# A change to a kernel

A Trainium2 kernel in raw Bass. Each change is traced through the code before it is run; then its result is given, and at the end why.

## The inputs

From the reference program:

~~~python
D_MODEL = 1024
BATCH = 1
SEQ = 512
DEPTH = 2
DEC_BATCH = 8
DEC_SEQ = 8
PAST_LEN = 4096
PAGE_SIZE = 128
N_AB = (DEPTH + 1) // 2
N_C = DEPTH // 2
D_A = D_MODEL // 2
POOL_WINDOWS = (2, 4, 8, 16)
N_POOL_GROUPS = len(POOL_WINDOWS)
POOL_GROUP = D_A // N_POOL_GROUPS
POOL_BUF = max(POOL_WINDOWS) - 1
D_B = D_MODEL // 2
CONV_K = 31
CONV_BUF = CONV_K - 1
D_C = D_MODEL
H_C = 8
CHUNK = 128
D_FF = 2816
FFN_K = 3
FFN_BUF = FFN_K - 1
EPS = 1e-6
kernel_name = "pool_conv_sgu_hybrid_step"
_drawn_inputs = setup_inputs
def setup_inputs(seed: int = 0) -> dict:
    key = jax.random.key(seed)
    ks = jax.random.split(key, 32)
    f32 = jnp.float32
    def nrm(k, shape, scale):
        return jax.random.normal(k, shape, f32) * scale
    return {
        "x_prompt": nrm(ks[0], (BATCH, SEQ, D_MODEL), 1.0),
        "x_sample": nrm(ks[1], (DEC_BATCH, DEC_SEQ, D_MODEL), 1.0),
        "state_pool": nrm(ks[2], (N_AB, DEC_BATCH, POOL_BUF, D_A), 1.0),
        "state_conv": nrm(ks[3], (N_AB, DEC_BATCH, CONV_BUF, D_B), 0.5),
        "state_ffn": nrm(ks[4], (DEPTH, DEC_BATCH, FFN_BUF, 2 * D_FF), 1.0),
        "mix_norm": 1.0 + nrm(ks[5], (DEPTH, D_MODEL), 0.02),
        "w_in_ab": nrm(ks[6], (N_AB, D_MODEL, D_A + 2 * D_B), D_MODEL ** -0.5),
        "pool_w": nrm(ks[7], (N_AB, N_POOL_GROUPS, POOL_GROUP, POOL_GROUP), POOL_GROUP ** -0.5),
        "pool_scale": 0.5 + nrm(ks[8], (N_AB, D_A), 0.05),
        "conv_w": nrm(ks[9], (N_AB, CONV_K, D_B), CONV_K ** -0.5),
        "conv_b": nrm(ks[10], (N_AB, D_B), 0.02),
        "conv_norm_g": 1.0 + nrm(ks[11], (N_AB, D_B), 0.02),
        "conv_norm_b": nrm(ks[12], (N_AB, D_B), 0.02),
        "w_out_ab": nrm(ks[13], (N_AB, D_A + D_B, D_MODEL), (D_A + D_B) ** -0.5),
        "w_in_c": nrm(ks[14], (N_C, D_MODEL, 2 * D_C), D_MODEL ** -0.5),
        "sgu_norm_g": 1.0 + nrm(ks[15], (N_C, D_C), 0.02),
        "sgu_norm_b": nrm(ks[16], (N_C, D_C), 0.02),
        "sgu_w": nrm(ks[17], (N_C, H_C, CHUNK, CHUNK), 0.5 * CHUNK ** -0.5),
        "sgu_bias": 1.0 + nrm(ks[18], (N_C, H_C, CHUNK), 0.1),
        "w_out_c": nrm(ks[19], (N_C, D_C, D_MODEL), D_C ** -0.5),
        "ffn_norm": 1.0 + nrm(ks[20], (DEPTH, D_MODEL), 0.02),
        "w_up": nrm(ks[21], (DEPTH, D_MODEL, 2 * D_FF), D_MODEL ** -0.5),
        "ffn_conv_w": nrm(ks[22], (DEPTH, FFN_K, 2 * D_FF), FFN_K ** -0.5),
        "ffn_conv_b": nrm(ks[23], (DEPTH, 2 * D_FF), 0.02),
        "w_down": nrm(ks[24], (DEPTH, D_FF, D_MODEL), D_FF ** -0.5),
        "final_norm": 1.0 + nrm(ks[25], (D_MODEL,), 0.02),
    }
def setup_inputs(seed=0):
    import zlib
    import numpy as np
    out = dict(_drawn_inputs(seed))
    spreads = {}
    factors = {'conv_b': 3.019,
     'conv_norm_g': 5.11,
     'conv_norm_b': 6.106,
     'sgu_norm_g': 23.207,
     'sgu_norm_b': 23.243,
     'ffn_conv_b': 3.2,
     'final_norm': 22.058,
     'pool_scale': 4.872,
     'ffn_norm': 2.768,
     'sgu_bias': 3.212}
    for name, (base, spread) in spreads.items():
        noise = np.random.default_rng([zlib.crc32(name.encode()), seed]).standard_normal(out[name].shape)
        drawn = base * np.exp(spread * noise) if base else spread * noise
        out[name] = __import__('jax').numpy.asarray(drawn.astype(out[name].dtype))
    for name, factor in factors.items():
        out[name] = (out[name] * factor).astype(out[name].dtype)
    return out
~~~

## The kernel

This version passes the check below. Parts that the changes do not touch are left out, as marked.

~~~python
from contextlib import ExitStack
import concourse.bass as bass
from concourse import mybir
F32 = mybir.dt.float32
F32R = mybir.dt.float32r
ALU = mybir.AluOpType
ACT = mybir.ActivationFunctionType
P = 128
PSUM_BANK = 512
WINDOWS = (2, 4, 8, 16)
def hybrid_trunk(nc, x_prompt, x_sample, state_pool, state_conv, state_ffn, mix_norm, w_in_ab, pool_w,
                 pool_scale, conv_w, conv_b, conv_norm_g, conv_norm_b, w_out_ab, w_in_c, sgu_norm_g,
# ... lines 13 to 15 left out
    _, PR, D = x_prompt.shape
    NS, DS, _ = x_sample.shape
    SM = NS * DS
    T = PR + SM
    HALF = T // 2
    KD = D // P
    DH = D // 2
    KH = DH // P
    DF = w_down.shape[1]
    KF = DF // P
    GROUPS = ((0, 8), (8, 8), (16, KF - 16))
# ... lines 27 to 34 stand in the diff
    EPS = 1e-6
    RT = CH + 1
    U_IN0 = 0
    N_IN0 = 3 * KH
    U_OUT0 = U_IN0 + N_IN0
    U_FFN0 = U_OUT0 + 2 * KD
    N_FFN = 2 * KF + len(GROUPS) * KD
    U_IN1 = U_FFN0 + N_FFN
    U_OUT1 = U_IN1 + 2 * KD
    U_FFN1 = U_OUT1 + KD
    U_FFN = (U_FFN0, U_FFN1)
# ... lines 46 to 53 stand in the diff
    for g, u in zip(POOL_ORDER, POOL_UNIT):
        IN0[u] = g
    assert KH == 4 and not any(u % 4 for u in (U_OUT0, U_FFN0, U_IN1, U_OUT1, U_FFN1, *U_GROUP))
    def tiles_of(u):
        if U_OUT0 <= u < U_FFN0:
            return KH
        for f in U_FFN:
# ... lines 61 to 81 left out
    GL = CB + PR + NS * (CB + DS)
# ... lines 83 to 91 left out
    with ExitStack() as ctx:
        def sb(name, shape, dt=F32):
            return ctx.enter_context(nc.sbuf_tensor(name, shape, dt))
        def sem(name):
            return ctx.enter_context(nc.semaphore(name))
        ctx.enter_context(nc.allow_non_contiguous_dma(reason="small state rows"))
        X = sb("residual", [P, KD, T])
        xh = sb("x_hi", [P, KD, T], F32R)
        xl = sb("x_lo", [P, KD, T], F32R)
        hh = sb("h_hi", [P, KD, T], F32R)
        hl = sb("h_lo", [P, KD, T], F32R)
# ... lines 103 to 106 left out
        state_T = sb("ffn_state_T", [P, 2, NS * FB, 2 * KF])
# ... lines 108 to 110 left out
        sq = sb("squares", [P, 2, T])
        sqacc = sb("squares_sum", [P, T])
        poolw = sb("pool_w_sb", [P, KH, P])
        eps = sb("eps", [P, 1])
        std = sb("std", [P, RT])
# ... lines 116 to 129 left out
        x_rows = cut(0, RT, D)
        conv_o = cut(0, KH, T)
        ag = cut(KH * T, 4, T)
        X1 = RT * D
        par_rows = cut(X1, 6, P)
        pool_rows = cut(X1 + 6 * P, DH)
        conv_rows = cut(X1 + 6 * P + DH, 2, DH)
        pool_tmp = [cut(2 * KH * T, XL), cut(2 * KH * T + XL, XL)]
        D0 = 2 * KH * T + 2 * XL + 2
        d_t = [cut(D0, T), cut(D0 + T, T), sq[:, 0, :], sq[:, 1, :]]
# ... lines 140 to 145 stand in the diff
        out_rows0 = [ag[:, 0, 0:DH], ag[:, 1, 0:DH], pool_tmp[0][:, 0:DH], pool_tmp[1][:, 0:DH]]
        state_rows = cut(XA0 + KH * XL, 2 * NS * FB * 2 * KF // P, P)
        up = cut(0, 2, UL)
        cv = cut(2 * UL, 3, CL)
        F0 = 2 * UL + 3 * CL
        stash = cut(F0, (FB + NS * FB), 2 * KF)
        stash_rows = cut(F0 + (FB + NS * FB) * 2 * KF, 7, P)
        F1 = F0 + (FB + NS * FB) * 2 * KF + 7 * P
        xg = cut(F1, 2, T)
        y_rows = cut(F1 + 2 * T, RT, D)
        V = cut(0, KD, T)
# ... lines 157 to 164 left out
        PS = ctx.enter_context(nc.psum_tensor("psum", [P, 8, PSUM_BANK], F32))
        acc = lambda slot: PS[:, 2 * slot:2 * slot + 2, 0:HALF]
        S0, S1, M0, M1 = 4, 5, 6, 7
        halves = lambda v: v.rearrange("p (a t) -> p a t", a=2)
        smp = lambda v, n=DS: v.rearrange("p (s t) -> p s t", t=n)
        ld_x = [sem(f"ld_x{q}") for q in range(KD // 2)]
        ld_xs, ld_mix = sem("ld_x_samples"), sem("ld_mix_norm")
        ld_p0, ld_par, ld_pw = sem("ld_p0"), sem("ld_par"), sem("ld_pool_w")
        ld_cs, ld_fs, ld_gw, ld_gb = sem("ld_conv_state"), sem("ld_ffn_state"), sem("ld_gate_w"), sem("ld_gate_b")
        raw_ready = [sem("raw_ready0"), sem("raw_ready1")]
        hi_ready, lo_ready, unit_done, acc_free = sem("w_hi_ready"), sem("w_lo_ready"), sem("unit_done"), sem("acc_free")
        const_ready, ident_ready, corr_ready = sem("const_ready"), sem("ident_ready"), sem("corr_ready")
        p0_T, p0_ready, xs_ready, xT = sem("p0_T"), sem("p0_ready"), sem("xs_ready"), sem("x_T")
        setup_T, setup_ready = sem("setup_T"), sem("setup_ready")
        x_ready, xh_ready, xl_ready = sem("x_ready"), sem("xh_ready"), sem("xl_ready")
        sq_ready, sq_added = sem("sq_ready"), sem("sq_added")
        var_mm, std_ready, rinv_ready, diag_ready = sem("var_mm"), sem("std_ready"), sem("rinv_ready"), sem("diag_ready")
        bc_mm, rstd_ready = sem("bc_mm"), sem("rstd_ready")
# ... lines 183 to 194 stand in the diff
        tap0_ready, tap1_ready, tap_ready = sem("tap0_ready"), sem("tap1_ready"), sem("tap_ready")
        silu_ready, h_ready, pad_ready, stash_ready = sem("silu_ready"), sem("h_ready"), sem("pad_ready"), sem("stash_ready")
        stash_T, stash_rows_ready, st_ffn = sem("stash_T"), sem("stash_rows_ready"), sem("st_ffn")
        gw_T, gw_copied, gw_ready = sem("gate_w_T_mm"), sem("gate_w_copied"), sem("gate_w_ready")
        bw_zero, bw_ready = sem("block_w_zero"), sem("block_w_ready")
        vsum = sem("vsum")
        vsq_ready, vsq_added = sem("vsq_ready"), sem("vsq_added")
        vn_ready, va_ready, v_T = sem("vn_ready"), sem("va_ready"), sem("v_T")
        vrow_ready, st_v, z_mm, zb_ready = sem("vrow_ready"), [sem("st_v0"), sem("st_v1")], sem("z_mm"), sem("zb_ready")
        uz_ready = sem("uz_ready")
        y_row_done = sem("y_row_done")
# ... lines 206 to 213 stand in the diff
            return par[:, bass.ds(i + PC[name], 1)]
        @block.sync
        def _(sp):
            def load(slot, u, src, nk):
                if not isinstance(u, int) or u >= 2:
                    sp.wait_ge(lo_ready, u - 1)
                sp.dma_start(w_raw[slot][:, 0:nk * P].rearrange("p (k n) -> p k n", k=nk), src)\
# ... lines 221 to 237 left out
            sp.dma_start(pool_rows[0:NS * PB, :], state_pool.rearrange("l s r d -> (l s r) d")).then_inc(ld_par, 16)
            sp.dma_start(par_rows[0:TAPS * KH, 1, :], conv_w.rearrange("l k (t p) -> (l k t) p", p=P)).then_inc(ld_par, 16)
# ... lines 240 to 283 left out
        def _(pe):
            def products(q, k, r_at, nk, rh, rl, first, final):
                for n, (w, r) in enumerate(((w_hi, rh), (w_hi, rl), (w_lo, rh))):
                    for half in range(2):
                        last = nc.tensor.matmul(PS[:, 2 * (q % 2) + half, 0:HALF], w[q][:, k * P:(k + 1) * P],
                                                r[:, r_at, half * HALF:(half + 1) * HALF],
                                                start=(first and n == 0), stop=(final and n == 2))
                return last
# ... lines 292 to 295 left out
            def unit(q, u, nk, rh, rl, ready=None, base=0, middle=None, r0=0, order=None):
                weights(u)
                order = order or range(nk)
                for at, k in enumerate(order):
                    if ready is not None:
                        pe.wait_ge(ready, base + at + 1)
                    last = products(q, k, r0 + k, nk, rh, rl, at == 0, at == nk - 1)
                    if middle is not None and at == nk // 2:
                        middle()
                last.then_inc(unit_done, 1)
# ... lines 306 to 315 left out
            def row_sums(src, first=True, final=True):
                for r in range(RT):
                    lo = r * P if r < CH else T - P
                    last = nc.tensor.matmul(PS[:, S0, r:r + 1], src[:, lo:lo + P], ones[:, 0:1],
                                            start=(first and r == 0), stop=(final and r == RT - 1),
                                            skip_group_check=True)
                return last
            def spread(r):
                pe.wait_ge(diag_ready, r + 1)
                nc.tensor.matmul(PS[:, M0, 0:PR], ones[:, :], diag[:, 0:CH, :], start=True, stop=True)
                nc.tensor.matmul(PS[:, M1, 0:SM], ones[:, :], diag[:, CH, P - SM:P], start=True, stop=True)\
                    .then_inc(bc_mm, 1)
# ... lines 328 to 340 left out
            def first_products(k):
                for q in range(2):
# ... lines 343 to 345 left out
                    last = products(q, k, k, KD, xh, xl, k == 0, k == KD - 1)
# ... lines 347 to 366 left out
            for c in range(KH):
                last = nc.tensor.transpose(PS[:, S1, c * NS * PB:(c + 1) * NS * PB],
                                           pool_rows[0:NS * PB, c * P:(c + 1) * P], ident[0:NS * PB, 0:NS * PB])
            last.then_inc(setup_T, 1)
            spread(0)
            at = 0
            for b, n in ((1, TAPS * KH), (2, FBLK), (3, FBLK), (4, FBLK), (5, FBLK)):
                last = nc.tensor.transpose(PS[:, S0, at:at + n], par_rows[0:n, b, :], ident[0:n, 0:n])
                at += n
            last.then_inc(setup_T, 1)
            pe.wait_ge(ld_cs, 32)
            pe.wait_ge(rstd_ready, 1)
            pe.wait_ge(p0_ready, 2)
            for b in range(2):
                for c in range(KH):
                    last = nc.tensor.transpose(PS[:, M0 + b, c * 4 * CB:(c + 1) * 4 * CB],
                                               conv_rows[0:4 * CB, b, c * P:(c + 1) * P],
                                               ident[0:4 * CB, 0:4 * CB])
                last.then_inc(setup_T, 1)
            def conv_taps(c):
                pe.wait_ge(glu_ready, 2 * c + 2)
# ... lines 388 to 394 stand in the diff
                    last = nc.tensor.matmul(PS[:, S1, 0:SM], tap_w[:, n, :],
                                            smp(glu[:, c, CB + PR:GL], CB + DS)[:, :, k:k + DS],
                                            start=(n == 0), stop=(n == PE_TAPS - 1))
                last.then_inc(conv_mm, 1)
            def pool_map(n):
                pe.wait_ge(d_ready, n + 1)
                if n == 0:
                    pe.wait_ge(ld_pw, 16)
                    pe.wait_ge(setup_ready, 4)
                else:
                    pe.wait_ge(ya_read, n)
                for half in range(2):
                    last = nc.tensor.matmul(PS[:, M0 + half, 0:HALF], poolw[:, POOL_ORDER[n], :],
                                            d_t[n][:, half * HALF:(half + 1) * HALF], start=True, stop=True)
                last.then_inc(pool_mm, 1)
            def conv_mean(c):
                for half in range(2):
                    last = nc.tensor.matmul(PS[:, M0 + half, 0:HALF], ones[:, :],
                                            conv_o[:, c, half * HALF:(half + 1) * HALF],
                                            start=(c == 0), stop=(c == KH - 1))
                return last
            def in_units(*us):
                for u in us:
# ... lines 418 to 466 stand in the diff
            for c in range(KH):
                last = nc.tensor.transpose(PS[0:SM, M1, c * P:(c + 1) * P], new_glu[:, c, :], ident[:, :])
            last.then_inc(so_T, 1)
            for m in range(1, 6):
                yb_unit(m)
            nb = 2 * NS * FB * 2 * KF // P
            pe.wait_ge(so_rows, 4)
            pe.wait_ge(ld_fs, 16)
            for b in range(nb):
                bank, c = (M0, M1, S1)[b // 4], b % 4
                last = nc.tensor.transpose(PS[:, bank, c * P:(c + 1) * P], state_rows[:, b, :], ident[:, :])
            last.then_inc(fs_T, 1)
# ... lines 479 to 484 left out
            def ffn(layer):
                n = 2 * layer + 1
                r = (2, 5)[layer]
                for g, ((t0, nt), ub) in enumerate(zip(GROUPS, U_GROUP)):
# ... lines 489 to 507 left out
                    if last_group:
# ... lines 509 to 511 left out
                        for b in range(7):
                            n_ = FB * 2 * KF if b == 0 else min(P, (FB + NS * FB) * 2 * KF - at)
                            last = nc.tensor.transpose(PS[0:n_, (M0, M1)[b // 4], (b % 4) * P:(b % 4 + 1) * P],
# ... lines 515 to 572 left out
            for half in range(2):
                last = nc.tensor.matmul(PS[:, S0 + half, 0:HALF], ones[:, :], sq[:, 0, half * HALF:(half + 1) * HALF],
# ... lines 575 to 609 left out
        def _(act):
            act.dma_start(par_rows[0:2 * KD, 0, :], flat(mix_norm)).then_inc(ld_mix, 16)
            act.dma_start(x_rows[0:SM, CH, :], xs_rows).then_inc(ld_xs, 16)
# ... lines 613 to 617 left out
            def split_n(u):
                if u < N_UNITS:
                    split(u % 4, u, u // 2, tiles_of(u))
            def norm_in(n, m, r, gname, gi):
                gain_hi(n, m, gname, gi)
                square(n, m, r)
            def gain_hi(n, m, gname, gi):
                act.wait_ge(*((x_ready, m + 1) if n == 0 else (acc_free, X_FINAL[n] + m + 1)))
                nc.scalar.activation(xh[:, m, :], X[:, m, :], ACT.Identity, bias=0.0,
                                     scale=pcol(gname, gi)).then_inc(xh_ready, 1)
# ... lines 628 to 641 stand in the diff
                act.wait_ge(bc_mm, r + 1)
                nc.scalar.activation(dst[:, 0:PR], PS[:, M0, 0:PR], ACT.Copy)
                nc.scalar.activation(dst[:, PR:T], PS[:, M1, 0:SM], ACT.Copy).then_inc(rstd_ready, 1)
            act.wait_ge(p0_T, 1)
            nc.scalar.activation(par[:, 0:2 * KD], PS[:, 0, 0:2 * KD], ACT.Copy).then_inc(p0_ready, 1)
            act.wait_ge(p0_ready, 1)
            for m in range(KD):
                act.wait_ge(xT, m + 1)
                nc.scalar.activation(X[:, m, PR:T], PS[:, S0 + 2 * (m % 2) + 1, 0:SM], ACT.Copy).then_inc(xs_ready, 1)
# ... lines 651 to 658 left out
            nc.scalar.activation(par[:, 2 * KD:NP0], PS[:, M1, P + 2 * KD:P + NP0], ACT.Copy).then_inc(p0_ready, 1)
            split_n(3)
            act.wait_ge(setup_T, 2)
            nc.scalar.activation(par[:, NP0:NPAR], PS[:, S0, 0:NPAR - NP0], ACT.Copy).then_inc(setup_ready, 1)
            for c in range(KH):
                last = nc.scalar.activation(
                    smp(xa[:, c, PB + PR:XL], PB + DS)[:, :, 0:PB],
                    smp(PS[:, S1, c * NS * PB:(c + 1) * NS * PB], PB), ACT.Copy)
            last.then_inc(setup_ready, 1)
            for b in range(2):
                act.wait_ge(setup_T, 3 + b)
                for c in range(KH):
                    last = nc.scalar.activation(
                        smp(glu[:, c, CB + PR:GL], CB + DS)[:, 4 * b:4 * b + 4, 0:CB],
                        smp(PS[:, M0 + b, c * 4 * CB:(c + 1) * 4 * CB], CB), ACT.Copy)
                last.then_inc(setup_ready, 1)
            def diagonals(c):
                if c:
                    act.wait_ge(conv_mm, c)
                else:
# ... lines 679 to 689 stand in the diff
                nc.scalar.activation(halves(d_t[n]), PS[:, M0:M1 + 1, 0:HALF], ACT.Identity, bias=0.0,
                                     scale=pcol("pool_scale", g)).then_inc(ya_read, 1)
                act.wait_ge(ya_read, n + 1)
                nc.scalar.activation(hh[:, g, :], d_t[n], ACT.Copy).then_inc(ya_hi, 1)
            diagonals(0)
            for u in range(1, N_IN0):
                split_n(u + 3)
                if u == 1:
# ... lines 698 to 719 stand in the diff
                act.dma_start(dst, dst_rows[0:n, :]).then_inc(st_out, 16)
            def conv_square(c):
# ... lines 722 to 745 stand in the diff
                        act.wait_ge(cn_ready, c + 1)
                        nc.scalar.activation(conv_o[:, c, :], conv_o[:, c, :], ACT.Silu, bias=pcol("conv_norm_b", c),
# ... lines 748 to 753 stand in the diff
                    act.wait_ge(so_T, 2)
                    state_rows_out(3, M0, CB, out_rows0[0], conv_prompt[0, 0])
                    state_rows_out(4, M1, SM, out_rows0[1], conv_sample[0, :, CB - DS:CB, :])
                if m == 6:
                    act.wait_ge(fs_T, 1)
                    st = state_T[:, :, :, :].rearrange("p l a b -> p (l a b)")
                    for b, (bank, n) in enumerate(((M0, 4 * P), (M1, 4 * P), (S1, 3 * P))):
# ... lines 761 to 763 left out
            def ffn(layer):
                n = 2 * layer + 1
                r = (2, 5)[layer]
                for g, ((t0, nt), ub) in enumerate(zip(GROUPS, U_GROUP)):
                    u0 = U_FFN[layer] + ub
                    c0 = layer * KF + t0
                    def product_hi(i):
                        act.wait_ge(h_ready, i + (c0 + 1))
                        dst = hh[:, i, :] if isinstance(i, int) else \
# ... lines 773 to 776 left out
                    def step(i, ahead, before=None, start=False):
                        for j in range(2):
# ... lines 779 to 787 left out
                            nc.scalar.activation(cv[:, j, :], up[:, j, 0:CL], ACT.Identity,
                                                 bias=pcol("ffn_conv_b", ti + layer * 2 * KF),
                                                 scale=pcol("ffn_conv_w", ti + layer * FK * 2 * KF)).then_inc(tap0_ready, 1)
# ... lines 791 to 805 left out
                    for m in range(KD):
# ... lines 807 to 820 left out
                        else:
# ... lines 822 to 824 left out
                            nc.scalar.activation(xg[:, m % 2, :], X[:, m, :], ACT.Identity, bias=0.0,
                                                 scale=pcol("final_norm", m)).then_inc(xg_ready, 1)
# ... lines 827 to 829 left out
            def stash_rows_out(layer):
# ... lines 831 to 835 left out
                nc.scalar.activation(sr[:, P:4 * P], PS[:, M0, P:4 * P], ACT.Copy).then_inc(stash_rows_ready, 1)
# ... lines 837 to 847 left out
            def take_y(m):
                act.wait_ge(y_T, m + 1)
                nc.scalar.activation(y_rows[:, 0:CH, m * P:(m + 1) * P],
                                     PS[:, M0, :].rearrange("p (r c) -> p r c", r=CH), ACT.Copy).then_inc(yrow_ready, 1)
                nc.scalar.activation(y_rows[P - SM:P, CH, m * P:(m + 1) * P], PS[P - SM:P, M1, 0:P], ACT.Copy)\
                    .then_inc(yrow_ready, 1)
            ffn(0)
            def v_square(m):
# ... lines 856 to 862 stand in the diff
                nc.scalar.activation(dst, V[:, m, :], ACT.Square).then_inc(vsq_ready, 1)
            split_n(U_IN1 + 3)
            root(3, D)
            take_rstd(3, rstd)
            split_n(U_IN1 + 4)
            act.wait_ge(gw_T, 1)
            act.wait_ge(ld_gb, 16)
            nc.scalar.activation(gate_w_T[:, 0:4, :], PS[:, M0, :].rearrange("p (h i) -> p h i", h=4), ACT.Copy)
            nc.scalar.activation(gate_w_T[:, 4:8, :], PS[:, M1, :].rearrange("p (h i) -> p h i", h=4), ACT.Copy)\
                .then_inc(gw_copied, 1)
            for m in range(2, KD):
                split_n(U_IN1 + m + 3)
                if m == 5:
                    act.wait_ge(gw_ready, 1)
                    act.wait_ge(bw_zero, 1)
                    for s in range(NS):
                        act.dma_start(block_w[s * DS:(s + 1) * DS, :, s * DS:(s + 1) * DS],
                                      gate_w_T[0:DS, :, 0:DS]).then_inc(bw_ready, 16)
            def v_affine(m):
                act.wait_ge(vn_ready, m + 1)
                nc.scalar.activation(V[:, m, :], V[:, m, :], ACT.Identity, bias=pcol("sgu_norm_b", m),
                                     scale=pcol("sgu_norm_g", m)).then_inc(va_ready, 1)
            def v_take(m):
# ... lines 886 to 891 left out
                nc.scalar.activation(v_rows[m % 2][0:SM, CH, :], PS[0:SM, M1, 0:P], ACT.Copy).then_inc(vrow_ready, 1)
                act.wait_ge(vrow_ready, 2 * m + 2)
                act.dma_start(sgu_v_prompt[0, 0, :, m * P:(m + 1) * P], v_rows[m % 2][:, CH - 1, :]).then_inc(st_v[m % 2], 16)
                act.dma_start(sgu_v_sample[0, :, :, m * P:(m + 1) * P].rearrange("s t p -> (s t) p"),
                              v_rows[m % 2][0:SM, CH, :]).then_inc(st_v[m % 2], 16)
# ... lines 897 to 939 left out
        def _(pool):
# ... lines 941 to 954 left out
            def split_n(u):
                if u < N_UNITS:
                    split(u % 4, u, tiles_of(u))
# ... lines 958 to 970 left out
            def windows(n):
                g = POOL_ORDER[n]
                pool.wait_ge(acc_free, U_IN0 + POOL_UNIT[n] + 1)
                if n == 0:
                    pool.wait_ge(corr_ready, sum(WINDOWS) - len(WINDOWS))
                    pool.wait_ge(setup_ready, 4)
                    pool.wait_ge(bc_mm, 1)
                else:
                    pool.wait_ge(d_ready, n)
                nc.gpsimd.tensor_copy(smp(new_x[:, g, :]), smp(xa[:, g, PB + PR:XL], PB + DS)[:, :, PB:])\
                    .then_inc(new_packed, 1)
                src, lo, width = xa[:, g, :], 0, 1
                for level in range(g + 1):
                    dst = pool_tmp[level % 2]
                    lo += width
                    nc.gpsimd.tensor_tensor(dst[:, lo:XL], src[:, lo:XL], src[:, lo - width:XL - width], ALU.add)\
                        .then_inc(win_step, 1)
                    steps[0] += 1
                    pool.wait_ge(win_step, steps[0])
                    src, width = dst, 2 * width
                w = WINDOWS[g]
                c0 = sum(WINDOWS[:g]) - g
                nc.gpsimd.tensor_tensor(src[:, PB:PB + w - 1], src[:, PB:PB + w - 1], corr[:, c0:c0 + w - 1], ALU.mult)\
                    .then_inc(win_step, 1)
                pool.wait_ge(win_step, steps[0] + 1)
                nc.gpsimd.tensor_scalar(src[:, PB:XL], src[:, PB:XL], 1.0 / w, 1.0, ALU.mult, ALU.mult)\
                    .then_inc(win_step, 1)
                steps[0] += 2
                pool.wait_ge(win_step, steps[0])
                nc.gpsimd.tensor_tensor(d_t[n][:, 0:PR], src[:, PB:PB + PR], xa[:, g, PB:PB + PR], ALU.subtract)
                new = lambda v: smp(v[:, PB + PR:XL], PB + DS)[:, :, PB:]
                nc.gpsimd.tensor_tensor(smp(d_t[n][:, PR:T]), new(src), new(xa[:, g, :]), ALU.subtract)\
                    .then_inc(d_ready, 1)
            def pool_lo(n):
                g = POOL_ORDER[n]
# ... lines 1006 to 1023 stand in the diff
            last.then_inc(new_packed, 1)
            for m in range(1, 2 * KD):
                split_n(U_OUT0 + m + 3)
                if m > KD:
                    add_square(1, m - KD)
            pool.wait_ge(st_out, 16 * 4)
            pool.wait_ge(xl_ready, 2 * KD)
            nc.gpsimd.memset(up[:, :, 0:FB], 0.0).then_inc(pads_zero, 1)
            def ffn(layer):
                for g, ((t0, nt), ub) in enumerate(zip(GROUPS, U_GROUP)):
# ... lines 1034 to 1041 left out
                    def step(i, ahead, start=False):
                        for j in range(2):
# ... lines 1044 to 1051 left out
                            dst = stash[:, :, ti:ti + 1] if isinstance(ti, int) else stash[:, :, bass.ds(ti, 1)]
                            nc.gpsimd.tensor_copy(dst[:, 0:FB, :].rearrange("p r o -> p (r o)"), up[:, j, PR:PR + FB])\
                                .then_inc(stash_ready, 1)
                            nc.gpsimd.tensor_copy(
                                dst[:, FB:, :].rearrange("p (s r) o -> p s (r o)", r=FB),
                                smp(up[:, j, FB + PR:UL], FB + DS)[:, :, DS:DS + FB]).then_inc(stash_ready, 1)
                    first = 0
                    if g == 0:
                        for e in range(2):
                            step(e, lambda j: split_n(u0 + 2 * e + j + 3), start=(e == 0))
                        first = 1
# ... lines 1063 to 1113 left out
        def _(dve):
# ... lines 1115 to 1119 left out
            def residual(u, m):
                dve.wait_ge(unit_done, u + 1)
                nc.vector.tensor_tensor(halves(X[:, m, :]), acc(u % 2), halves(X[:, m, :]), ALU.add)\
                    .then_inc(acc_free, 1)
            def factors(r):
# ... lines 1125 to 1127 left out
                if r < 6:
                    for t in range(RT):
                        last = nc.vector.tensor_scalar(diag[:, t, :], ident[:, :], rinv[:, t:t + 1], None, ALU.mult)
                    last.then_inc(diag_ready, 1)
            def scaled(u, dst):
                dve.wait_ge(unit_done, u + 1)
                nc.vector.tensor_tensor(halves(dst), acc(u % 2), halves(rstd[:, :]), ALU.mult).then_inc(acc_free, 1)
# ... lines 1135 to 1143 left out
            for k in range(KD):
                dve.wait_ge(xT, k + 1)
                nc.vector.tensor_copy(X[:, k, 0:PR], PS[:, S0 + 2 * (k % 2), :]).then_inc(x_ready, 1)
# ... lines 1147 to 1150 left out
            dve.wait_ge(rstd_ready, 1)
            def evacuate(u):
                if u in POOL_UNIT:
                    scaled_padded(u % 2, U_IN0 + u, xa[:, IN0[u], :], PB)
                    return
                p = PAIR_UNIT.index(u - u % 2)
                if p >= 2:
                    dve.wait_ge(glu_ready, 2 * p - 2)
                scaled(U_IN0 + u, ag[:, 2 * (p % 2) + u % 2, :])
            def make_glu(c):
                if c == 0:
                    dve.wait_ge(pads_zero, 2)
                    dve.wait_ge(setup_ready, 4)
                a_t, g_t = ag[:, 2 * (c % 2), :], ag[:, 2 * (c % 2) + 1, :]
                dve.wait_ge(sig_ready, c + 1)
                nc.vector.tensor_tensor(glu[:, c, CB:CB + PR], a_t[:, 0:PR], g_t[:, 0:PR], ALU.mult)\
                    .then_inc(glu_ready, 1)
                nc.vector.tensor_tensor(smp(glu[:, c, CB + PR:GL], CB + DS)[:, :, CB:], smp(a_t[:, PR:T]),
                                        smp(g_t[:, PR:T]), ALU.mult).then_inc(glu_ready, 1)
# ... lines 1170 to 1182 stand in the diff
                                                                 op0=ALU.mult, op1=ALU.add)
                        ins.then_inc(conv_step, 1)
                        steps_made[0] += 1
# ... lines 1186 to 1193 stand in the diff
            make_glu(0)
            conv(0, 0)
            evacuate(2)
            conv(0, 1)
# ... lines 1198 to 1237 stand in the diff
                nc.vector.tensor_tensor(conv_o[:, c, :], conv_o[:, c, :], rstd[:, :], ALU.mult).then_inc(cn_ready, 1)
            residual(U_OUT0 + 6, 6)
            for c in range(KH):
                dve.wait_ge(hh_ready, c + 1)
                nc.vector.tensor_tensor(hl[:, KH + c, :], conv_o[:, c, :], hh[:, KH + c, :].bitcast(F32), ALU.subtract)\
                    .then_inc(h_lo_ready, 1)
            residual(U_OUT0 + 7, 7)
            for m in range(KD):
                dve.wait_ge(acc_free, U_OUT0 + m + 1)
                residual(U_OUT0 + KD + m, m)
                x_lo(1, m, "ffn_norm", m)
            def ffn(layer):
                n = 2 * layer + 1
                r = (2, 5)[layer]
                for g, ((t0, nt), ub) in enumerate(zip(GROUPS, U_GROUP)):
                    u0 = U_FFN[layer] + ub
                    c0 = layer * KF + t0
                    def product_lo(i):
# ... lines 1256 to 1262 left out
                        nc.vector.tensor_tensor(smp(lo_[:, PR:T]), smp(cv[:, 2, PR:PR + NS * (FB + DS)], FB + DS)[:, :, FB:],
                                                smp(hi_[:, PR:T].bitcast(F32)), ALU.subtract).then_inc(h_lo_ready, 1)
# ... lines 1265 to 1396 left out
~~~

## The check

Each version is built for the chip and then run in the instruction-level simulator with its race detector on. The run must end, and the outputs must be finite and agree with the reference within bounds. A version can fail by a data race, a semaphore race, a deadlock, NaN or inf, wrong values, a read of memory that it has not written, or a refusal by the build. The simulator fills memory that was never written with NaN and refuses most reads of bytes that still belong to an earlier tile.

## Change 1, to the kernel above

~~~diff
--- before.py
+++ after.py
@@ -27,8 +27,8 @@
     PB = state_pool.shape[2]
     CB = state_conv.shape[2]
     TAPS = CB + 1
-    PE_TAPS = 7
-    V_TAPS = TAPS - PE_TAPS
+    PE_TAPS, G_TAPS = 6, 5
+    V_TAPS = TAPS - PE_TAPS - G_TAPS
     FB = state_ffn.shape[2]
     FK = FB + 1
     CH = PR // P
@@ -46,8 +46,8 @@
     N_UNITS = U_FFN1 + N_FFN
     U_GROUP = [sum(2 * n + KD for _, n in GROUPS[:g]) for g in range(len(GROUPS))]
     POOL_ORDER = tuple(reversed(range(KH)))
-    PAIR_UNIT = (0, 2, 4, 8)
-    POOL_UNIT = (6, 7, 10, 11)
+    PAIR_UNIT = (0, 2, 6, 10)
+    POOL_UNIT = (4, 5, 8, 9)
     IN0 = [None] * N_IN0
     for c, u in enumerate(PAIR_UNIT):
         IN0[u], IN0[u + 1] = KH + c, 2 * KH + c
@@ -140,6 +140,8 @@
         XA0 = X1 + 6 * P + 3 * DH
         xa = cut(XA0, KH, XL)
         glu = cut(XA0 + KH * XL, KH, GL)
+        g_conv = [conv_o[:, 1, :], conv_o[:, 2, :], ag[:, 0, :], ag[:, 1, :]]
+        g_prod = [state_T.rearrange("p l a b -> p (l a b)")[:, q * T:(q + 1) * T] for q in range(2)]
         tap_w = cut(XA0 + KH * XL + KH * GL, PE_TAPS, P)
         new_x = sqacc[:, 0:KH * SM].rearrange("p (a b) -> p a b", a=KH)
         new_glu = sqacc[:, KH * SM:2 * KH * SM].rearrange("p (a b) -> p a b", a=KH)
@@ -183,12 +185,13 @@
         sig_ready, glu_ready = sem("sig_ready"), sem("glu_ready")
         conv_step, pads_zero = sem("conv_step"), sem("pads_zero")
         tap_w_ready, conv_mm, conv_whole = sem("tap_w_ready"), sem("conv_mm"), sem("conv_whole")
+        tap_product, pool_tap, pe_added = sem("tap_product"), sem("pool_tap"), sem("pe_added")
         new_packed = sem("new_packed")
         win_step, d_ready = sem("win_step"), sem("d_ready")
         pool_mm, hh_ready, h_lo_ready = sem("pool_mm"), sem("hh_ready"), sem("h_lo_ready")
         ya_read, ya_hi, ya_ready = sem("ya_read"), sem("ya_hi"), sem("ya_ready")
         mean_mm, cent_ready = sem("mean_mm"), sem("cent_ready")
-        csq_ready, csq_used = sem("csq_ready"), sem("csq_used")
+        csq_ready, csq_added = sem("csq_ready"), sem("csq_added")
         cn_ready, cs_ready = sem("cn_ready"), sem("cs_ready")
         so_T, so_rows, st_out = sem("state_out_T"), sem("state_out_rows"), sem("st_out")
         fs_T, fs_ready = sem("ffn_state_T_mm"), sem("ffn_state_ready")
@@ -206,8 +209,6 @@
         xg_ready, y_T, yrow_ready, y_scaled, st_y = sem("xg_ready"), sem("y_T"), sem("yrow_ready"), sem("y_scaled"), sem("st_y")
         st_state = sem("st_state")
         block = ctx.enter_context(nc.Block())
-        def sums(r):
-            return r if r < 2 else r - 1
         def pcol(name, i):
             if isinstance(i, int):
                 return par[:, PC[name] + i:PC[name] + i + 1]
@@ -388,7 +389,7 @@
                 if c:
                     pe.wait_ge(conv_whole, c)
                 for n in range(PE_TAPS):
-                    k = V_TAPS + n
+                    k = TAPS - PE_TAPS + n
                     pe.wait_ge(tap_w_ready, PE_TAPS * c + n + 1)
                     nc.tensor.matmul(PS[:, S0, 0:PR], tap_w[:, n, :], glu[:, c, k:k + PR],
                                      start=(n == 0), stop=(n == PE_TAPS - 1))
@@ -418,49 +419,46 @@
                     unit(u % 4, U_IN0 + u, KD, xh, xl)
             in_units(2, 3)
             conv_taps(0)
-            in_units(4, 5, 6, 7)
+            in_units(4, 5, 6)
             conv_taps(1)
-            in_units(8, 9)
+            in_units(7, 8)
             pool_map(0)
+            in_units(9)
+            pool_map(1)
+            in_units(10, 11)
             conv_taps(2)
-            in_units(10)
-            pool_map(1)
-            in_units(11)
             pool_map(2)
-            conv_taps(3)
             pool_map(3)
-            pe.wait_ge(ya_read, KH)
+            def ya_unit(m):
+                unit(m % 4, U_OUT0 + m, KH, hh, hl, ya_ready if m == 0 else None, 0, order=POOL_ORDER)
+            ya_unit(0)
             for c in range(KH - 1):
                 pe.wait_ge(conv_whole, c + 1)
                 conv_mean(c)
-            def ya_unit(m):
-                unit(m % 4, U_OUT0 + m, KH, hh, hl, ya_ready if m == 0 else None, 0, order=POOL_ORDER)
-            ya_unit(0)
-            ya_unit(1)
+            conv_taps(KH - 1)
+            for m in range(1, 4):
+                ya_unit(m)
             pe.wait_ge(conv_whole, KH)
             conv_mean(KH - 1).then_inc(mean_mm, 1)
-            ya_unit(2)
-            ya_unit(3)
-            for c in range(KH):
-                pe.wait_ge(csq_ready, c + 1)
-                row_sums(sq[:, c % 2, :], first=(c == 0), final=(c == KH - 1)).then_inc(csq_used, 1)
+            ya_unit(4)
+            pe.wait_ge(csq_added, KH - 1)
+            row_sums(d_t[0]).then_inc(var_mm, 1)
+            ya_unit(5)
             pe.wait_ge(cent_ready, KH)
+            spread(1)
+            ya_unit(6)
+            pe.wait_ge(rstd_ready, 2)
             for g in range(KH):
                 nc.tensor.transpose(PS[0:PB, M0, g * P:(g + 1) * P], xa[:, g, PR:PR + PB], ident[:, :])
             pe.wait_ge(new_packed, KH)
             for g in range(KH):
                 last = nc.tensor.transpose(PS[0:SM, M1, g * P:(g + 1) * P], new_x[:, g, :], ident[:, :])
             last.then_inc(so_T, 1)
-            ya_unit(4)
-            ya_unit(5)
-            pe.wait_ge(so_rows, 2)
-            spread(1)
-            ya_unit(6)
             ya_unit(7)
             def yb_unit(m):
                 unit(m % 4, U_OUT0 + KD + m, KH, hh, hl, h_lo_ready if m == 0 else None, 0, r0=KH)
             yb_unit(0)
-            pe.wait_ge(rstd_ready, 2)
+            pe.wait_ge(so_rows, 2)
             for c in range(KH):
                 nc.tensor.transpose(PS[0:CB, M0, c * P:(c + 1) * P], glu[:, c, PR:PR + CB], ident[:, :])
             pe.wait_ge(new_packed, KH + 1)
@@ -628,14 +626,14 @@
             def square(n, m, r):
                 if m == 0:
                     if r:
-                        act.wait_ge(var_mm, sums(r))
+                        act.wait_ge(var_mm, r)
                         act.wait_ge(bc_mm, r)
                 elif m >= 3:
                     act.wait_ge(sq_added, (KD - 1) * n + m - 2)
                 dst = sqacc[:, :] if m == 0 else sq[:, m % 2, :]
                 nc.scalar.activation(dst, X[:, m, :], ACT.Square).then_inc(sq_ready, 1)
             def root(r, width):
-                act.wait_ge(var_mm, sums(r + 1))
+                act.wait_ge(var_mm, r + 1)
                 nc.scalar.activation(std[:, :], PS[:, S0, 0:RT], ACT.Sqrt, bias=eps[:, 0:1],
                                      scale=1.0 / width).then_inc(std_ready, 1)
             def take_rstd(r, dst):
@@ -679,11 +677,24 @@
                     act.wait_ge(setup_ready, 1)
                 for n in range(PE_TAPS):
                     nc.scalar.activation(tap_w[:, n, :], ident[:, :], ACT.Copy,
-                                         scale=pcol("conv_w", (V_TAPS + n) * KH + c)).then_inc(tap_w_ready, 1)
+                                         scale=pcol("conv_w", (TAPS - PE_TAPS + n) * KH + c)).then_inc(tap_w_ready, 1)
             def sigmoid(p):
                 act.wait_ge(acc_free, PAIR_UNIT[p] + 2)
                 gate_t = ag[:, 2 * (p % 2) + 1, :]
                 nc.scalar.activation(gate_t, gate_t, ACT.Sigmoid).then_inc(sig_ready, 1)
+            def products(c):
+                act.wait_ge(glu_ready, 2 * c + 2)
+                act.wait_ge(setup_ready, 4)
+                for k in range(G_TAPS):
+                    n = c * (G_TAPS - 1) + k - 1
+                    dst = g_conv[c] if k == 0 else g_prod[n % 2]
+                    if k and n >= 2:
+                        act.wait_ge(pool_tap, n - 1)
+                    for o, win in ((dst[:, 0:PR], glu[:, c, k:k + PR]),
+                                   (smp(dst[:, PR:T]), smp(glu[:, c, CB + PR:GL], CB + DS)[:, :, k:k + DS])):
+                        last = nc.scalar.activation(o, win, ACT.Identity, bias=pcol("conv_b", c) if k == 0 else 0.0,
+                                                    scale=pcol("conv_w", k * KH + c))
+                    last.then_inc(tap_product, 1)
             def pool_hi(n):
                 g = POOL_ORDER[n]
                 act.wait_ge(pool_mm, n + 1)
@@ -698,22 +709,26 @@
                     sigmoid(0)
                 if u == 3:
                     sigmoid(1)
+                    products(0)
                 if u == 4:
                     diagonals(1)
                 if u == 5:
+                    products(1)
+                if u == 7:
                     sigmoid(2)
                 if u == 8:
                     diagonals(2)
                 if u == 9:
-                    sigmoid(3)
+                    products(2)
+                    pool_hi(0)
                 if u == 10:
-                    pool_hi(0)
-                    diagonals(3)
-                if u == 11:
                     pool_hi(1)
+            sigmoid(3)
+            split_n(U_OUT0 + 3)
+            diagonals(3)
             pool_hi(2)
-            split_n(U_OUT0 + 3)
             pool_hi(3)
+            products(3)
             def state_rows_out(first, bank, n, dst_rows, dst):
                 nc.scalar.activation(dst_rows[0:n, :], PS[0:n, bank, :], ACT.Copy).then_inc(so_rows, 1)
                 act.wait_ge(so_rows, first)
@@ -722,24 +737,14 @@
                 act.wait_ge(cent_ready, c + 1)
                 if c == 0:
                     act.wait_ge(ya_ready, KH)
-                if c >= 2:
-                    act.wait_ge(csq_used, c - 1)
-                nc.scalar.activation(sq[:, c % 2, :], conv_o[:, c, :], ACT.Square).then_inc(csq_ready, 1)
+                nc.scalar.activation(d_t[c], conv_o[:, c, :], ACT.Square).then_inc(csq_ready, 1)
             for m in range(1, KD):
                 split_n(U_OUT0 + m + 3)
-                if m == 2:
-                    conv_square(0)
-                    conv_square(1)
-                if m == 3:
-                    conv_square(2)
-                    conv_square(3)
                 if m == 4:
-                    act.wait_ge(csq_used, KH)
-                    nc.scalar.activation(std[:, :], PS[:, S0, 0:RT], ACT.Sqrt, bias=eps[:, 0:1],
-                                         scale=1.0 / DH).then_inc(std_ready, 1)
-                    act.wait_ge(so_T, 1)
-                    state_rows_out(1, M0, PB, out_rows0[2], pool_prompt[0, 0])
-                    state_rows_out(2, M1, SM, out_rows0[3], pool_sample[0, :, PB - DS:PB, :])
+                    for c in range(KH):
+                        conv_square(c)
+                if m == 5:
+                    root(1, DH)
                 if m == 6:
                     take_rstd(1, rstd)
                     for c in range(KH):
@@ -748,6 +753,10 @@
                                              scale=pcol("conv_norm_g", c)).then_inc(cs_ready, 1)
                         act.wait_ge(cs_ready, c + 1)
                         nc.scalar.activation(hh[:, KH + c, :], conv_o[:, c, :], ACT.Copy).then_inc(hh_ready, 1)
+                if m == 7:
+                    act.wait_ge(so_T, 1)
+                    state_rows_out(1, M0, PB, out_rows0[2], pool_prompt[0, 0])
+                    state_rows_out(2, M1, SM, out_rows0[3], pool_sample[0, :, PB - DS:PB, :])
             for m in range(KD):
                 split_n(U_OUT0 + KD + m + 3)
                 if m == 0:
@@ -856,7 +865,7 @@
                 act.wait_ge(cent_ready, KH + m + 1)
                 if m == 0:
                     act.wait_ge(bc_mm, 4)
-                    act.wait_ge(var_mm, sums(4))
+                    act.wait_ge(var_mm, 4)
                 elif m >= 3:
                     act.wait_ge(vsq_added, m - 2)
                 dst = sqacc[:, :] if m == 0 else sq[:, m % 2, :]
@@ -1006,18 +1015,34 @@
                 pool.wait_ge(ya_hi, n + 1)
                 nc.gpsimd.tensor_tensor(hl[:, g, :], d_t[n], hh[:, g, :].bitcast(F32), ALU.subtract)\
                     .then_inc(ya_ready, 1)
+            def conv(c):
+                for k in range(1, G_TAPS):
+                    n = c * (G_TAPS - 1) + k - 1
+                    pool.wait_ge(tap_product, G_TAPS * c + k + 1)
+                    if n:
+                        pool.wait_ge(pool_tap, n)
+                    nc.gpsimd.tensor_tensor(g_conv[c], g_conv[c], g_prod[n % 2], ALU.add)\
+                        .then_inc(pool_tap, 1)
             for u in range(N_IN0):
                 split_n(u + 3)
-                if u == 7:
+                if u == 3:
+                    conv(0)
+                if u == 5:
+                    conv(1)
                     windows(0)
-                if u == 8:
+                if u == 6:
                     windows(1)
-            windows(2)
+                if u == 9:
+                    conv(2)
+                if u == 10:
+                    windows(2)
             windows(3)
-            for n in range(3):
-                pool_lo(n)
+            pool_lo(0)
+            pool_lo(1)
             split_n(U_OUT0 + 3)
+            pool_lo(2)
             pool_lo(3)
+            conv(3)
             pool.wait_ge(glu_ready, 2 * KH)
             for c in range(KH):
                 last = nc.gpsimd.tensor_copy(smp(new_glu[:, c, :]), smp(glu[:, c, CB + PR:GL], CB + DS)[:, :, CB:])
@@ -1170,13 +1195,15 @@
             steps_made = [0]
             def conv(c, third):
                 dve.wait_ge(glu_ready, 2 * c + 2)
-                for k in range(third * V_TAPS // 3, (third + 1) * V_TAPS // 3):
+                if c and third == 0:
+                    dve.wait_ge(conv_whole, min(c, 2))
+                for k in range(G_TAPS + third * V_TAPS // 3, G_TAPS + (third + 1) * V_TAPS // 3):
                     w = pcol("conv_w", k * KH + c)
                     sides = ((conv_o[:, c, 0:PR], glu[:, c, k:k + PR]),
                              (smp(conv_o[:, c, PR:T]), smp(glu[:, c, CB + PR:GL], CB + DS)[:, :, k:k + DS]))
                     for o, win in sides:
-                        if k == 0:
-                            ins = nc.vector.tensor_scalar(o, win, w, pcol("conv_b", c), ALU.mult, ALU.add)
+                        if k == G_TAPS:
+                            ins = nc.vector.tensor_scalar(o, win, w, None, ALU.mult)
                         else:
                             dve.wait_ge(conv_step, steps_made[0] - 1)
                             ins = nc.vector.scalar_tensor_tensor(out=o, in0=win, scalar=w, in1=o,
@@ -1186,8 +1213,13 @@
             def combine(c):
                 dve.wait_ge(conv_mm, c + 1)
                 dve.wait_ge(conv_step, 2 * V_TAPS * (c + 1))
-                nc.vector.tensor_tensor(conv_o[:, c, 0:PR], PS[:, S0, 0:PR], conv_o[:, c, 0:PR], ALU.add)
+                nc.vector.tensor_tensor(conv_o[:, c, 0:PR], PS[:, S0, 0:PR], conv_o[:, c, 0:PR], ALU.add)\
+                    .then_inc(pe_added, 1)
                 nc.vector.tensor_tensor(conv_o[:, c, PR:T], PS[:, S1, 0:SM], conv_o[:, c, PR:T], ALU.add)\
+                    .then_inc(pe_added, 1)
+                dve.wait_ge(pool_tap, (G_TAPS - 1) * (c + 1))
+                dve.wait_ge(pe_added, 2 * c + 2)
+                nc.vector.tensor_tensor(conv_o[:, c, :], conv_o[:, c, :], g_conv[c], ALU.add)\
                     .then_inc(conv_whole, 1)
             evacuate(0)
             evacuate(1)
@@ -1198,40 +1230,45 @@
             evacuate(3)
             make_glu(1)
             conv(0, 2)
-            conv(1, 0)
             evacuate(4)
             combine(0)
+            conv(1, 0)
+            evacuate(5)
             conv(1, 1)
-            evacuate(5)
+            evacuate(6)
             conv(1, 2)
-            evacuate(6)
+            evacuate(7)
+            combine(1)
             make_glu(2)
             conv(2, 0)
-            evacuate(7)
-            combine(1)
+            evacuate(8)
             conv(2, 1)
-            evacuate(8)
+            evacuate(9)
             conv(2, 2)
-            evacuate(9)
+            evacuate(10)
+            evacuate(11)
             make_glu(3)
             conv(3, 0)
-            evacuate(10)
             combine(2)
+            residual(U_OUT0, 0)
             conv(3, 1)
-            evacuate(11)
+            residual(U_OUT0 + 1, 1)
             conv(3, 2)
             combine(3)
-            residual(U_OUT0, 0)
-            residual(U_OUT0 + 1, 1)
+            residual(U_OUT0 + 2, 2)
             dve.wait_ge(mean_mm, 1)
             for c in range(KH):
                 nc.vector.scalar_tensor_tensor(out=halves(conv_o[:, c, :]), in0=PS[:, M0:M1 + 1, 0:HALF],
                                                scalar=-1.0 / DH, in1=halves(conv_o[:, c, :]), op0=ALU.mult,
                                                op1=ALU.add).then_inc(cent_ready, 1)
-            residual(U_OUT0 + 2, 2)
             residual(U_OUT0 + 3, 3)
+            for c in (0, 2):
+                dve.wait_ge(csq_ready, c + 2)
+                nc.vector.tensor_tensor(d_t[c], d_t[c], d_t[c + 1], ALU.add).then_inc(csq_added, 1)
+            dve.wait_ge(csq_added, 2)
+            nc.vector.tensor_tensor(d_t[0], d_t[0], d_t[2], ALU.add).then_inc(csq_added, 1)
+            residual(U_OUT0 + 4, 4)
             factors(1)
-            residual(U_OUT0 + 4, 4)
             residual(U_OUT0 + 5, 5)
             dve.wait_ge(rstd_ready, 2)
             for c in range(KH):
~~~

### Trace

1. Hunks in order.
 - Tap split becomes PE 6, new G 5, DVE 31-6-5 = 20.
 - `PAIR_UNIT` (0,2,6,10), `POOL_UNIT` (4,5,8,9).
 - New views `g_conv` (conv_o 1, conv_o 2, ag 0, ag 1) and `g_prod` (two T-wide pieces of `state_T`).
 - Semaphores `tap_product`, `pool_tap`, `pe_added`, `csq_added`; `csq_used` and `sums` go.
 - PE: tap index, unit order, variance by one `row_sums(d_t[0])`, `spread(1)` ahead of the state transposes (M0, M1).
 - ACT: `products`, squares into `d_t[c]`, `root(1)`, state rows moved to m == 7.
 - Pool: `conv`, with windows and pool_lo moved.
 - DVE: 20 taps, a three-part combine, new order, square sums.

2. Sizes. T = 576, so `g_prod` needs 1152 elements; `state_T` holds 2*16*44 = 1408. Its printed write is the ACT copy at yb m == 6. The last `g_prod` read is in Pool conv(3), which `combine(3)` awaits with `pool_tap` 16, and ACT passes `cent_ready` before m == 6. The lines around `state_T`'s declaration are left out. `tap_w` shrinks.

3. Tap coverage. ACT/Pool take k = 0..4. DVE thirds give 5..10, 11..17, 18..24. PE uses `TAPS - PE_TAPS + n` = 25..30, and the diagonals use the same index. Bias enters once, at k == 0 of `products`. DVE's first tap k == 5 writes without accumulating. All 31 taps are summed once.

4. Could a product slot be overwritten early? Product n uses slot n%2 and waits `pool_tap >= n-1`, meaning adds 0..n-2 are complete. n=2 waits 1, n=5 waits 4, n=15 waits 14. Pool's add n waits `tap_product >= 5c+k+1`: c=0,k=1 gives 2 (base and first product); c=3,k=4 gives 20. Each in-place Pool add waits `pool_tap >= n`. Both directions are ordered.

5. Does `g_conv` collide with its hosts? conv_o 1 is overwritten by `conv(1, 0)`, which waits `conv_whole` 1, set by the final add of `combine(0)`. conv_o 2 is guarded by `min(2,2)` = 2. conv(3) writes conv_o 3, which is no side buffer. ag 0 held pair 2's value until `glu_ready` 6, and `products(2)` waits exactly 6. ag 1 is reused after `glu_ready` 8. Pair 3 fills ag 2 and 3. `out_rows0` uses ag 0 and 1 only after `so_T` 2, past combine(3). No overlap in time.

6. Are halos ready for `products`? `glu_ready` 2c+2 follows `make_glu(0)`, which waits `pads_zero` 2; the sample halo is covered by `setup_ready` 4, which is 1+1+2 increments. conv_o and ag alias x_rows; evacuation of units 0 and 1 follows the transposes of x, so the old bytes are consumed.

7. In-place combine. The PE part adds 0:PR and PR:T, `pe_added` 2c+2, then `g_conv` is added after `pool_tap` 4(c+1). The Trainium skill's VectorE page says a same-engine read after write is not made safe by DRAIN, and the `pe_added` wait covers it. `conv_step` waits 40(c+1); combine(2) runs after conv(3,0), so 120 is already passed.

8. Input phase run for a cycle.
 - PE does 2, 3, taps 0, 4, 5, 6. Unit 6 needs evacuation 4, which precedes `combine(0)` on DVE.
 - taps 1 needs `conv_whole` 1, hence `pool_tap` 4. ACT issues products(0) at u=3, needing `glu_ready` 2; Pool conv(0) at u=3 needs weights up to 6, split before it.
 - combine(1) needs products(1) at ACT u=5, after split 8 (unit 4 done), and Pool conv(1), also after split 8.
 - `make_glu(2)` needs sigmoid(2) at u=7, after split 10 (unit 6 done), which PE did before taps 1.
 - Evacuation 6 waits `glu_ready` 2; evacuation 10 waits 4. All met.

9. Middle to end. ACT u=9 splits 12 (unit 8 done), runs products(2) against Pool conv(2) at u=9, then `pool_hi(0)`. PE's pool_map(1) waits `ya_read` 1, so it comes after. products(2) needs only glu 6, reached without unit 9. u=10 needs unit 9, u=11 needs unit 10, available after pool_map(1) and evacuation 8. sigmoid(3) waits acc_free 12; DVE evacuates 11 before make_glu(3). diagonals(3) waits `conv_mm` 3; taps 2 follow unit 11. pool_hi(2) and (3) pair with windows(2) and (3). products(3) comes after pool_hi(3); Pool conv(3) after pool_lo(3). The same order on both sides, so no cycle.

10. The removed `pe.wait_ge(ya_read, KH)`: can `conv_mean` overwrite M0/M1 under ACT's read? `ya_unit(0)` waits `ya_ready` 1..4. The fourth comes from pool_lo(3), behind `ya_hi` 4, itself behind `ya_read` 4. That chain closes the bank hazard. The mean group stays open across taps 3 and ya units, which use S0/S1 and banks 0..3, so no start flag clears M0/M1.

11. Output phase. Units 1..3 need residual 0 and 1, both before combine(3). Residual 2 precedes the mean wait and frees slot 0 for unit 4. ACT m=4 splits U_OUT0+7 (unit 3 done), then squares after `cent_ready`. Residual 3 precedes the square sums. `row_sums` waits `csq_added` 3; S0 was released by `conv_whole` 4. root(1) waits `var_mm` 2, the new second increment, so plain r+1 is now the right count for later rounds. factors(1) comes after residual 4; unit 4 is done before row_sums.

12. Square buffers. `d_t` was read by pool_lo; ACT waits `ya_ready` 4 before overwriting. After these squares, ACT rewrites sq only after `square(1,0,2)` waits `var_mm` 2.

13. M0/M1 afterwards. spread(1) follows `cent_ready` 4; the transposes follow `rstd_ready` 2; glu transposes follow `so_rows` 2. ACT reaches m=7 after split U_OUT0+10, needing unit 6, which PE ran before the transposes. `so_T` 1 does not depend on anything later in ACT. sqacc's new_x and new_glu survive until square(1,0), behind ACT's `so_T` 2 wait.

14. Engine legality. Pool touches only SBUF; ACT reads SBUF with a per-partition scale; combine has at most one PSUM input per instruction. The `state_T.rearrange` call is made on the tensor itself where other printed code indexes first; the DRAM `state_pool.rearrange` uses the same form.

15. Forecast. No fault emerged. The riskiest new access is `conv_mean(0)` writing M0/M1 after the removed `ya_read` wait, closed by the `ya_ready` waits in `ya_unit(0)`; the reuse of conv_o 1 is closed by `dve.wait_ge(conv_whole, min(c, 2))`. Residual risk lies in the left-out lines around `state_T`. A pass is expected.

Verdict before the run: it passes the check (chance of passing: 85 in 100).

### Result

The version passed the check.

## Why change 1 passed

A near version deadlocked:

~~~text
DeadlockException: Deadlock detected!
simulate(): machine quiescent with 10 timeline(s) still parked — deadlock:
  Core 0: PL waits for ACT, ACT waits for PL.
  The program has branches, so an instruction said to be still to come may never run.
  Core 0: PL is stuck at I-9410 (TensorTensor, kernel.py:962): w_hi_ready (Sem115) is 9 and must be >= 10. ACT I-7564 (Activation, kernel.py:615) would add 1, but comes 5 instructions after I-7557, where ACT is stuck; 146 more instructions would add to it.
[cut]
~~~

From that version to this one:

~~~diff
--- before.py
+++ after.py
@@ -1029,9 +1029,8 @@
                     conv(0)
                 if u == 5:
+                    conv(1)
                     windows(0)
                 if u == 6:
                     windows(1)
-                if u == 7:
-                    conv(1)
                 if u == 9:
                     conv(2)
~~~

The easiest place to break was the hand-off between ACT's `products(1)` and Pool's `conv(1)`. `g_prod` has two slots, so for n >= 2 ACT waits `pool_tap >= n - 1`. In `products(1)`, n = 6 (k = 3) waits `pool_tap` 5. `conv(0)` supplies only 4 adds, so the fifth must come from `conv(1)`. ACT runs `products(1)` at u == 5, before it splits unit 9 at u == 6. Pool's own split of unit 9 waits for ACT's.

Here Pool calls `conv(1)` at u == 5, directly after `split_n(8)` and before that split. The adds therefore start while ACT is still in `products(1)`.

The near version called `conv(1)` at u == 7. Its message shows Pool stuck with `w_hi_ready` at 9 and needing 10, which is the tenth split, unit 9. ACT was stuck shortly before the Activation that would supply it. ACT's own wait is not printed; it is likely `pool_tap` 5, where the code's cycle closes.

The rule comes from the code and the message: each engine's stream runs in order, so Pool must reach the add before it waits for weights that ACT produces after the add.

The trace in hindsight. The forecast was right. Step 8 decided it: it set `products(1)` and "Pool conv(1), also after split 8" side by side. It did not say that Pool's next split, unit 9, needs ACT to be past `products(1)`, so the near fault was closed by placement rather than by following `pool_tap` 5. Step 4 had the slot rule right.

Step 9 is false in "products(2) needs only glu 6". It also waits `setup_ready` 4 and, for n = 8 to 11, `pool_tap` 7 to 10, the last two (9 and 10) from Pool's `conv(2)`.

Steps 2 and 13 rested partly on left-out lines, around `state_T` and around the later use of `sqacc`. The result settles step 14's doubt: the build accepted `state_T.rearrange`. It settles nothing about the chip, which was not run.

To carry over. When one engine fills a two-slot buffer that another drains, and both also take part in a per-unit weight hand-off, write out both call orders and check that the draining call comes before the drainer's first weight wait that the filler meets only after its fills.
